# A change to a kernel

A Trainium2 kernel in raw Bass. Each change is traced through the code before it is run; then its result is given, and at the end why.

## The inputs

From the reference program:

~~~python
D_MODEL = 2048
BATCH = 1
SEQ = 256
DEPTH = 2
N_MIXERS = 2
N_RET_LAYERS = (DEPTH + 1) // 2
N_NSA_LAYERS = DEPTH // 2
EPS = 1e-6
NEG_INF = -1e30
FORCE_SCORE = 1e4
RET_HEADS = 8
RET_DK = D_MODEL // RET_HEADS
RET_DV = 2 * RET_DK
RET_QK_W = RET_HEADS * RET_DK
RET_V_W = RET_HEADS * RET_DV
RET_IN = 2 * RET_QK_W + 2 * RET_V_W
RET_CHUNK = 128
NSA_HEADS = 16
NSA_GROUPS = 4
NSA_REP = NSA_HEADS // NSA_GROUPS
NSA_DH = D_MODEL // NSA_HEADS
NSA_WIDTH = NSA_HEADS * NSA_DH
NSA_KV = NSA_GROUPS * NSA_DH
NSA_BRANCHES = 3
NSA_IN = NSA_WIDTH + 6 * NSA_KV + NSA_HEADS * NSA_BRANCHES + NSA_WIDTH
CMP_LEN = 32
CMP_STRIDE = 16
SLC_BLOCK = 64
TOP_N = 16
WINDOW = 512
Q_BLOCK = 128
kernel_name = "interleaved_retention_nsa_gated_hybrid"
_drawn_inputs = setup_inputs
def setup_inputs(seed: int = 0) -> dict:
    key = jax.random.key(seed)
    ks = jax.random.split(key, 14)
    nrm = lambda k, shape, scale: jax.random.normal(k, shape, jnp.float32) * scale
    return {
        "x": nrm(ks[0], (BATCH, SEQ, D_MODEL), 1.0),
        "norm_g": 1.0 + nrm(ks[1], (DEPTH, D_MODEL), 0.01),
        "ret_w_in": nrm(ks[2], (N_RET_LAYERS, D_MODEL, RET_IN), D_MODEL ** -0.5),
        "ret_w_out": nrm(ks[3], (N_RET_LAYERS, RET_V_W, D_MODEL), RET_V_W ** -0.5),
        "nsa_w_in": nrm(ks[4], (N_NSA_LAYERS, D_MODEL, NSA_IN), D_MODEL ** -0.5),
        "nsa_cmp_pos_k": nrm(ks[5], (N_NSA_LAYERS, CMP_LEN, NSA_DH), 0.1),
        "nsa_cmp_w1_k": nrm(ks[6], (N_NSA_LAYERS, CMP_LEN * NSA_DH, NSA_DH), (CMP_LEN * NSA_DH) ** -0.5),
        "nsa_cmp_w2_k": nrm(ks[7], (N_NSA_LAYERS, NSA_DH, NSA_DH), NSA_DH ** -0.5),
        "nsa_cmp_pos_v": nrm(ks[8], (N_NSA_LAYERS, CMP_LEN, NSA_DH), 0.1),
        "nsa_cmp_w1_v": nrm(ks[9], (N_NSA_LAYERS, CMP_LEN * NSA_DH, NSA_DH), (CMP_LEN * NSA_DH) ** -0.5),
        "nsa_cmp_w2_v": nrm(ks[10], (N_NSA_LAYERS, NSA_DH, NSA_DH), NSA_DH ** -0.5),
        "nsa_w_out": nrm(ks[11], (N_NSA_LAYERS, NSA_WIDTH, D_MODEL), NSA_WIDTH ** -0.5),
        "final_g": 1.0 + nrm(ks[12], (D_MODEL,), 0.01),
    }
def setup_inputs(seed=0):
    import zlib
    import numpy as np
    out = dict(_drawn_inputs(seed))
    spreads = {}
    factors = {'norm_g': 4.853, 'nsa_cmp_pos_k': 8.0, 'nsa_cmp_pos_v': 3.87, 'final_g': 5.806}
    for name, (base, spread) in spreads.items():
        noise = np.random.default_rng([zlib.crc32(name.encode()), seed]).standard_normal(out[name].shape)
        drawn = base * np.exp(spread * noise) if base else spread * noise
        out[name] = __import__('jax').numpy.asarray(drawn.astype(out[name].dtype))
    for name, factor in factors.items():
        out[name] = (out[name] * factor).astype(out[name].dtype)
    return out
~~~

## The kernel

This version passes the check below. Parts that the changes do not touch are left out, as marked.

~~~python
from contextlib import ExitStack
import concourse.bass as bass
from concourse import mybir
F32 = mybir.dt.float32
F32R = mybir.dt.float32r
ACT = mybir.ActivationFunctionType
ALU = mybir.AluOpType
AX = mybir.AxisListType
P = 128
EPS = 1e-6
COLS = 512
KPC = 4
RING = 4
BRANCHES = 3
CMP_LEN, CMP_STRIDE = 32, 16
RET_HEADS = 8
NSA_HEADS = 16
def known(n, value):
    return type(n) is int and n == value
def trunk(nc, x, norm_g, ret_w_in, ret_w_out, nsa_w_in, cmp_pos_k, cmp_w1_k, cmp_w2_k, cmp_pos_v,
          cmp_w1_v, cmp_w2_v, nsa_w_out, final_g, identity, decay, neg_slopes, distance,
          cmp_seen, out):
    _, S, D = x.shape
    TT = S // P
    KT = D // P
    H = RET_HEADS
    DK = D // H
    G = NSA_HEADS // 4
    R = NSA_HEADS // G
    DH = D // NSA_HEADS
    KV = G * DH
    NC = (S - CMP_LEN) // CMP_STRIDE + 1
    NG = NSA_HEADS * BRANCHES
    GATE_COL = D + 6 * KV
    Z_COL = GATE_COL + NG
    CG = D // COLS
    FULL = [(NC, NC + P), (2 * NC + P, 2 * NC + 3 * P)]
    CMP_AT = [0, NC + P]
    SCORES = 2 * NC + 3 * P
    assert TT == 2 and DK == 256 and KV == COLS and R * DH == COLS and CG == RING == KPC == 4
    ret_in = ret_w_in[0].rearrange("(k p) n -> p k n", p=P)
    ret_out = ret_w_out[0].rearrange("(k p) n -> p k n", p=P)
    nsa_in = nsa_w_in[0].rearrange("(k p) n -> p k n", p=P)
    nsa_out = nsa_w_out[0].rearrange("(k p) n -> p k n", p=P)
    x_rows = x[0].rearrange("(t p) d -> p t d", p=P)
    out_rows = out[0].rearrange("(t p) d -> p t d", p=P)
    with ExitStack() as ctx:
        def sb(name, shape, dt=F32):
            return ctx.enter_context(nc.sbuf_tensor(name, shape, dt))
        def sem(name):
            return ctx.enter_context(nc.semaphore(name))
# ... lines 52 to 61 left out
        low_part = [stage_row[:, i * S:(i + 1) * S] for i in range(3)]
        ksT = sb("ksT", [P, G, NC + S])
        kwT = sb("kwT", [P, G, S])
        vs = sb("vs", [P, TT, KV])
        vw = sb("vw", [P, TT, KV])
        ident = sb("ident", [P, P])
        dist = sb("dist", [P, SCORES])
        seen = sb("seen", [P, 1])
        slopes = sb("slopes", [P, NSA_HEADS])
        cols = sb("cols", [P, 96])
        gates = sb("gates", [P, TT, NG])
        vcmp = sb("vcmp", [NC, G * DH])
        sumsq = sb("sumsq", [P, TT, CG])
        meansq = sb("meansq", [P, TT])
        rstd = sb("rstd", [P, 3, TT])
        minus_half = sb("minus_half", [P, TT])
        bn6 = sb("bn6", [P, TT, 6])
        mv = sb("mv", [P, TT, 2])
# ... lines 80 to 87 left out
        with ExitStack() as first_layer:
            def early(name, shape, dt=F32):
                return first_layer.enter_context(nc.sbuf_tensor(name, shape, dt))
# ... lines 91 to 94 left out
            qT = early("qT", [P, 2, S])
            kT = early("kT", [P, 2, S])
            sT = early("sT", [P, 3 * P])
            sT_hi = early("sT_hi", [P, 3 * P], F32R)
            sT_lo = early("sT_lo", [P, 3 * P], F32R)
        y_sb = silu_gate
        arena = sb("arena", [P, 7616])
        def piece(at, *dims):
            n = 1
            for d in dims:
                n *= d
            v = arena[:, at:at + n]
            if len(dims) == 2:
                v = v.rearrange("p (a b) -> p a b", a=dims[0])
            if len(dims) == 3:
                v = v.rearrange("p (a b c) -> p a b c", a=dims[0], b=dims[1])
            return v
        w1 = piece(0, CMP_LEN, DH)
        rawT = piece(4096, G, S)
        window = piece(5120, CMP_LEN, G * NC)
        vw_row = vw[:, :, :].rearrange("p t n -> p (t n)")
        gate_w = vw_row[:, 0:KT * NG].rearrange("p (k n) -> p k n", k=KT)
        w2 = vw_row[:, KT * NG:KT * NG + DH]
        hidden = vw_row[:, KT * NG + DH:KT * NG + DH + G * NC]
        pT = piece(0, 2, 3, R * P)
        pTc = piece(3072, TT, R * P)
        silu_zT = piece(4096, R, S)
        y32 = silu_zT
        qhT = piece(5120, R, S)
        prob = piece(6144, 2, SCORES)
        v_now = piece(6144 + 2 * SCORES, 4, P)
        gatesT = arena[0:NG, 0:S]
        vc_now = arena[0:NC, 7488:7488 + DH]
        final_gain = piece(0, D)
        gained = w_raw[:, :, 0:TT, :]
        pair_banks = [[ctx.enter_context(nc.psum_tensor(f"acc{a}{t}", [P, COLS], F32)) for t in range(TT)] for a in range(2)]
        side = [ctx.enter_context(nc.psum_tensor(f"side{i}", [P, COLS], F32)) for i in range(4)]
        acc = pair_banks + [side[0:2]]
        parts = [pair_banks[m // 2][m % 2] for m in range(4)]
# ... lines 134 to 153 left out
        y_ready = sem("y_ready")
        yT_psum, yT_hi_done, yT_done = sem("yT_psum"), sem("yT_hi_done"), sem("yT_done")
        rstd_row_psum, rstd_row_ready = sem("rstd_row_psum"), sem("rstd_row_ready")
        window_ready, hid_psum, hid_ready, cmp_psum, cmp_ready = sem("window_ready"), sem("hid_psum"), sem("hid_ready"), sem("cmp_psum"), sem("cmp_ready")
        gw_hi, gw_done, gates_psum, gates_ready = sem("gw_hi"), sem("gw_done"), sem("gates_psum"), sem("gates_ready")
        gatesT_psum, gatesT_ready = sem("gatesT_psum"), sem("gatesT_ready")
        score_psum, score_read, negmax_ready, exp_done = sem("score_psum"), sem("score_read"), sem("negmax_ready"), sem("exp_done")
        recip_done, factor_done, prob_ready = sem("recip_done"), sem("factor_done"), sem("prob_ready")
        pT_psum, pT_ready, v_now_ready, pv_psum = sem("pT_psum"), sem("pT_ready"), sem("v_now_ready"), sem("pv_psum")
        zT_ready = sem("zT_ready")
        y32_done, nsa_hi_done, nsa_yT_done = sem("y32_done"), sem("nsa_hi_done"), sem("nsa_yT_done")
        last_tile0, last_added = sem("last_tile0"), sem("last_added")
        gained_done, final_dve, final_act = sem("gained_done"), sem("final_dve"), sem("final_act")
        RET_C = 16
        def ret_q(h):
            return 4 * h - 1 if not known(h, 0) else 0
        RET_TAIL_Q = 4 * H - 1
        KV_Q = RET_TAIL_Q + 1
        KV_COLS = [D + i * KV for i in range(4)] + [0, D + 4 * KV, D + 5 * KV]
        KV_GROUPS = len(KV_COLS)
        def nsa_q(g):
            return KV_Q + KV_GROUPS + 3 * g - (0 if known(g, 0) else 1)
        NSA_TAIL_Q = nsa_q(G - 1) + 2
        def nsa_chunks(g):
            return ["z"] * 4 + ([] if known(g, G - 1) else ["q"] * 4) + ([] if known(g, 0) else ["out"] * 4)
        def bank_free(pair, bank, uses):
            return acc_free[pair], 2 * uses - 1 + bank
        def ret_uses(h):
            return 4 * h - 2 if not known(h, 0) else 0
        RET_TAIL_USES = 4 * H - 2
        KV_T = {0: 0, 1: 1, 2: 2, 4: 3, 5: 4}
        KV_USES = RET_TAIL_USES + 2
        NSA_USES = (KV_USES + len(KV_T) + 1, KV_USES + len(KV_T))
        def nsa_uses(g):
            return tuple(u if known(g, 0) else u + 4 * g - 2 for u in NSA_USES)
        def z_at(g):
            return H + len(KV_T) + 2 * g
        SCORES_AFTER = ({0: (0, 1), 2: (0, 2), 4: (0, 3)},
# ... lines 192 to 194 left out
        PROBS_AFTER = ((0, 2, 4, 6), (2, 4, 6, 8), (1, 3, 5, 7), (0, 2, 4, 6))
        VALUES_IN = (7, 9, 8, 7)
        SILU_AT = (6, 6, 5, 6)
        def scored_before(g, c):
            return SCORES_AFTER[g].get(c - 1) if c else SCORES_AFTER[g - 1].get(11) if g else None
        FIRST_SCORES = 4 * KV_GROUPS - 3
        NSA_TAIL_USES = tuple(u + 3 for u in nsa_uses(G - 1))
        def out_projected(g):
            return chunk_done, 4 * nsa_q(g) + len(nsa_chunks(g))
        def group_yT(g):
            return last_group_yT if known(g, G - 1) else (yT_hi, yT_lo)
        def added(n, j):
            pair = j % 2
            return bank_free(pair, 1, (RET_TAIL_USES if n == 1 else NSA_TAIL_USES[pair]) + j // 2 + 1)
# ... lines 209 to 211 left out
            def chunk(q, s, halves):
                if not known(q, 0):
                    sp.wait_ge(lo_done, 4 * q + s - 3)
                for to, src in halves:
                    sp.dma_start(to, src).then_inc(raw_in[s], 16)
            def by_rows(s, w, k0, col):
                return [(w_raw[:, s, 2 * i:2 * i + 2, :], w[:, bass.ds(k0 + 2 * i, 2), bass.ds(col, COLS)]) for i in range(2)]
            def by_columns(s, w, k0, col_a, col_b):
                return [(w_raw[:, s, :, i * DK:(i + 1) * DK], w[:, k0:k0 + KPC, bass.ds(c, DK)]) for i, c in enumerate((col_a, col_b))]
            def ret_inputs(h):
                q = ret_q(h)
                for c in range(12):
                    s = c % RING
                    if c < 4:
                        if known(h, 0):
                            sp.dma_start(res[:, :, s * COLS:(s + 1) * COLS], x_rows[:, :, s * COLS:(s + 1) * COLS]).then_inc(x_in[s], 16)
                        chunk(q, s, by_columns(s, ret_in, KPC * s, h * DK, D + h * DK))
                    elif c < 8:
                        chunk(q + 1, s, by_rows(s, ret_in, KPC * s, 2 * D + h * COLS))
                    else:
                        chunk(q + 2, s, by_rows(s, ret_in, KPC * s, 4 * D + h * COLS))
            def outputs(q, w, head):
                for j in range(CG):
                    chunk(q, j, by_rows(j, w, head * KPC, j * COLS))
# ... lines 236 to 243 left out
            def sparse(g):
                for c, kind in enumerate(nsa_chunks(g)):
                    at, s = nsa_q(g) + c // RING, c % RING
                    if kind == "z":
                        chunk(at, s, by_rows(s, nsa_in, KPC * s, Z_COL + g * COLS))
                    elif kind == "q":
                        chunk(at, s, by_rows(s, nsa_in, KPC * s, g * COLS + COLS))
                    else:
                        chunk(at, s, by_rows(s, nsa_out, (g - 1) * KPC, s * COLS))
# ... lines 253 to 264 left out
        def _(pool):
# ... lines 266 to 274 left out
            def token_factor(n, tiles, step):
                pool.wait_ge(meansq_done, step + 1)
                pool.tensor_scalar(meansq[:, tiles], meansq[:, tiles], 1.0 / D, EPS, ALU.mult, ALU.add).then_inc(rstd_step, 1)
                pool.wait_ge(rstd_step, step + 1)
                pool.tensor_tensor(rstd[:, n, tiles], meansq[:, tiles], minus_half[:, tiles], ALU.pow).then_inc(rstd_done, 1)
            def head_factor(h):
                pool.wait_ge(mv_done, TT * h + TT)
                pool.tensor_tensor(head_rstd[:, :], mv[:, :, 1], eps[:, :], ALU.add).then_inc(head_rstd_step, 1)
                pool.wait_ge(head_rstd_step, h + 1)
                pool.tensor_tensor(head_rstd[:, :], head_rstd[:, :], minus_half[:, :], ALU.pow).then_inc(head_rstd_done, 1)
            token_factor(0, slice(0, TT), 0)
            head_factor(0)
            with pool.Fori(1, H) as h:
                head_factor(h)
            pool.wait_ge(yT_done, H)
            pool.dma_start(w1, cmp_w1_k[0].rearrange("(l d) n -> d l n", d=DH)).then_inc(w1_in, 16)
            pool.dma_start(w2[:, :], cmp_w2_k[0]).then_inc(w2_in, 16)
            pool.dma_start(gate_w, nsa_in[:, :, GATE_COL:GATE_COL + NG]).then_inc(w1_in, 16)
            token_factor(1, slice(0, TT), 1)
            pool.wait_ge(hid_psum, 1)
            pool.dma_start(w1, cmp_w1_v[0].rearrange("(l d) n -> d l n", d=DH)).then_inc(w1_in, 16)
            pool.wait_ge(cmp_psum, 1)
            pool.dma_start(w2[:, :], cmp_w2_v[0]).then_inc(w2_in, 16)
            def group_values(g):
                if not known(g, 0):
                    pool.wait_ge(pv_psum, g)
                for b, v in enumerate((vs, vw)):
                    pool.tensor_copy(v_now[:, 2 * b:2 * b + 2, :], v[:, :, bass.ds(g * DH, DH)])
                pool.tensor_copy(vc_now[:, :], vcmp[:, bass.ds(g * DH, DH)]).then_inc(v_now_ready, 1)
            pool.wait_ge(v_taken, 2)
            pool.wait_ge(cmp_ready, 2)
            group_values(0)
            with pool.Fori(1, G) as g:
                group_values(g)
            pool.wait_ge(pv_psum, G)
            pool.dma_start(final_gain, final_g.rearrange("(o d) -> o d", o=1).to_broadcast([P, D])).then_inc(gain_in, 16)
            for t in range(TT):
                token_factor(2, slice(t, t + 1), 2 + t)
        @block.scalar
        def _(act):
            def high(q, s):
                act.wait_ge(raw_in[s], 32 * q + 32)
                if not known(q, 0):
                    act.wait_ge(chunk_done, 4 * q + s - 3)
                act.copy(w_hi[:, s, :, :], w_raw[:, s, :, :]).then_inc(hi_done, 1)
            def ahead(q, c):
                high(q + (c + 3) // RING, (c + 3) % RING)
            def norm_high(layer, j):
                act.wait_ge(hT_psum, CG * layer + j + 1)
                if layer == 0 and j == 0:
                    act.wait_ge(cols_ready, 1)
                for i in range(KPC):
                    k = KPC * j + i
                    ins = act.activation(hT_hi[:, k, :], side[2 * (j % 2) + i // 2][:, (i % 2) * S:(i % 2 + 1) * S], ACT.Copy,
                                         scale=cols[:, KT * layer + k:KT * layer + k + 1])
                ins.then_inc(hT_hi_done, 1)
            def squares(n, j):
                if n == 0:
                    act.wait_ge(x_in[j], 16)
                    act.wait_ge(cols_psum, 2)
                else:
                    act.wait_ge(*added(n, j))
                if n or j:
                    act.wait_ge(squares_done, CG * n + j)
                for t in range(TT):
                    ins = act.activation(stage[:, t, :], res[:, t, j * COLS:(j + 1) * COLS], ACT.Square, accum_out=sumsq[:, t, j:j + 1])
                ins.then_inc(squares_done, 1)
# ... lines 342 to 347 left out
            for i in range(2):
                act.copy(w_hi[:, 0, 2 * i:2 * i + 2, :], w_raw[:, 0, 2 * i:2 * i + 2, :]).then_inc((first_hi, hi_done)[i], 1)
            norm_high(0, 1)
            high(0, 1)
            squares(0, 0)
            squares(0, 1)
            def take_low(at, chunk, first_two, which=range(4)):
                for m in which:
                    act.wait_ge(*((part_done, 3 * at + m + 1) if m < 3 else (chunk_done, chunk)))
                    if m == 3:
                        act.wait_ge(*bank_free(0, 0, first_two))
                    act.copy(low_part[m % 3], parts[m][:, S:2 * S]).then_inc(low_copied, 1)
            def high_yT(h):
                act.wait_ge(yT_psum, h + 1)
                to = last_head_yT[0] if known(h, H - 1) else yT_hi
                for i in range(2):
                    act.copy(to[:, 2 * i:2 * i + 2, :], side[2 + i][:, :].rearrange("p (a b) -> p a b", a=2)).then_inc(yT_hi_done, 1)
            def retention(h):
                first = known(h, 0)
                q = ret_q(h)
                n0 = 4 * q
                for c in range(12 if first else RET_C):
# ... lines 370 to 380 left out
                    if c == 6:
                        act.wait_ge(sT_masked, h + 1)
                        act.copy(sT_hi[:, :], sT[:, :]).then_inc(sT_hi_done, 1)
                    if c == 7:
                        act.wait_ge(chunk_done, n0 + 8)
# ... lines 386 to 412 left out
            def compress(n):
                act.wait_ge(hid_psum, n + 1)
                act.activation(hidden[:, :], side[2][:, 0:G * NC], ACT.Silu).then_inc(hid_ready, 1)
            def head_exps(g, r):
                u = R * g + r
                act.wait_ge(negmax_ready, u + 1)
                for b in range(2):
                    for t, (a, z) in enumerate(FULL):
                        act.activation(prob[:, b, a:z], prob[:, b, a:z], ACT.Exp, bias=negmax[:, t, b + 1:b + 2],
                                       accum_out=sums[:, t, b + 1:b + 2])
                for t, a in enumerate(CMP_AT):
                    ins = act.activation(prob[:, 0, a:a + NC], prob[:, 0, a:a + NC], ACT.Exp, bias=negmax[:, t, 0:1], accum_out=sums[:, t, 0:1])
                ins.then_inc(exp_done, 1)
            for c in range(4 * KV_GROUPS):
# ... lines 427 to 429 left out
                if c == 3:
                    act.wait_ge(rstd_row_psum, 1)
                    act.wait_ge(squares_done, 2 * CG)
                    act.copy(rstd_row, side[0][:, 0:S]).then_inc(rstd_row_ready, 1)
                if c % 4 == 3 and c // 4 in KV_T:
                    i = KV_T[c // 4]
                    take_low(H + i, 4 * KV_Q + c + 1, KV_USES + i + 1)
                if c in (5, 9):
                    compress(0 if c == 5 else 1)
                if c in (6, 10):
                    n = 0 if c == 6 else 1
                    act.wait_ge(cmp_psum, n + 1)
                    if n == 0:
                        act.copy(ksT[:, :, 0:NC], side[3][:, 0:G * NC].rearrange("p (g c) -> p g c", g=G)).then_inc(cmp_ready, 1)
                    else:
                        act.copy(vcmp[:, :], side[3][0:NC, :]).then_inc(cmp_ready, 1)
                if c == 16:
                    act.wait_ge(w1_in, 32)
                    act.copy(yT_hi[:, 0:3, :].rearrange("p a b -> p (a b)"), gate_w.rearrange("p a b -> p (a b)")).then_inc(gw_hi, 1)
                if c == 26:
                    act.wait_ge(gates_psum, 1)
                    for t in range(TT):
                        act.activation(gates[:, t, :], acc[0][1][:, t * NG:(t + 1) * NG], ACT.Sigmoid, scale=rstd[:, 1, t:t + 1]).then_inc(acc_free[0], 1)
                if c == FIRST_SCORES + 1:
                    head_exps(0, 0)
            def take_pT(g, r):
                act.wait_ge(pT_psum, R * g + r + 1)
                for b in range(2):
                    act.copy(pT[:, b, :, r * P:(r + 1) * P], side[b][:, 0:3 * P].rearrange("p (a b) -> p a b", a=3))
                    ins = act.copy(pTc[0:NC, b, r * P:(r + 1) * P], side[b][0:NC, 3 * P:4 * P])
                ins.then_inc(pT_ready, 1)
            def silu_z(g):
                act.wait_ge(scaled, z_at(g) - H + 1)
                act.activation(silu_zT, silu_zT, ACT.Silu).then_inc(zT_ready, 1)
            def high_y(g):
                if not known(g, 0) and not known(g, G - 1):
                    act.wait_ge(*out_projected(g))
                for t in range(TT):
                    tok = slice(t * P, (t + 1) * P)
                    act.wait_ge(y32_done, TT * g + t + 1)
                    act.copy(group_yT(g)[0][:, :, tok], y32[:, :, tok]).then_inc(nsa_hi_done, 1)
            def sparse(g):
                q = nsa_q(g)
                kinds = nsa_chunks(g)
                for c in range(len(kinds)):
                    taken = None
                    if c == 3:
                        taken = z_at(g), 4 * q + 4, nsa_uses(g)[0] + 1
                    if c == 7 and kinds[7] == "q":
                        taken = z_at(g) + 1, 4 * q + 8, nsa_uses(g)[0] + 2
                    if taken:
                        take_low(*taken, range(3))
                    else:
                        ahead(q, c)
                    if scored_before(g, c):
                        head_exps(*scored_before(g, c))
                    if taken:
                        take_low(*taken, range(3, 4))
                        ahead(q, c)
                    if c == SILU_AT[g]:
                        silu_z(g)
                    if c in PROBS_AFTER[g]:
                        take_pT(g, PROBS_AFTER[g].index(c))
                high_y(g)
# ... lines 494 to 509 left out
        def _(dve):
            def low(q, s):
                dve.wait_ge(hi_done, 4 * q + s + 1)
                dve.tensor_tensor(w_lo[:, s, :, :], w_raw[:, s, :, :], w_hi[:, s, :, :].bitcast(F32), ALU.subtract).then_inc(lo_done, 1)
            def ahead(q, c):
                low(q + (c + 3) // RING, (c + 3) % RING)
            def norm_low(layer, j):
                dve.wait_ge(hT_hi_done, CG * layer + j + 1)
                for i in range(KPC):
                    k = KPC * j + i
                    ins = dve.scalar_tensor_tensor(out=hT_lo[:, k, :], in0=side[2 * (j % 2) + i // 2][:, (i % 2) * S:(i % 2 + 1) * S],
                                                   scalar=cols[:, KT * layer + k:KT * layer + k + 1], in1=hT_hi[:, k, :].bitcast(F32),
                                                   op0=ALU.mult, op1=ALU.subtract)
                ins.then_inc(hT_done, 1)
            def mean_square(n):
                dve.wait_ge(squares_done, CG * n + CG)
                if n:
                    dve.wait_ge(rstd_done, n)
                dve.tensor_reduce(meansq[:, :], sumsq[:, :, :], AX.X, ALU.add).then_inc(meansq_done, 1)
            def add_residual(chunk, pair, j):
                dve.wait_ge(chunk_done, chunk + 1)
                for t in range(TT):
                    at = res[:, t, j * COLS:(j + 1) * COLS]
                    dve.tensor_tensor(at, acc[pair][t][:, :], at, ALU.add).then_inc(acc_free[pair], 1)
            def take_v(chunk, to):
                dve.wait_ge(chunk_done, chunk)
                for t in range(TT):
                    ins = dve.tensor_scalar(to[:, t, :], side[t][:, :], rstd[:, 1, t:t + 1], None, ALU.mult)
                ins.then_inc(v_taken, 1)
            def take_T(at, *to):
                for m in range(4):
                    dve.wait_ge(low_copied, 4 * at + m + 1)
                    dve.tensor_tensor(to[m], parts[m][:, 0:S], low_part[m % 3], ALU.add).then_inc(acc_free[m // 2], 1)
            def scale_T(to, uses, scale=1.0):
                row = bass.AP(rstd_row.tensor, rstd_row.offset, [rstd_row.ap[0], [0, 4], [1, S]])
                for pair in range(2):
                    dve.wait_ge(*bank_free(pair, 1, uses[pair]))
                dve.scalar_tensor_tensor(out=to, in0=to, scalar=scale, in1=row, op0=ALU.mult, op1=ALU.mult).then_inc(scaled, 1)
# ... lines 548 to 551 left out
            for i in range(2):
                dve.wait_ge((first_hi, hi_done)[i], 1)
                half = slice(2 * i, 2 * i + 2)
                dve.tensor_tensor(w_lo[:, 0, half, :], w_raw[:, 0, half, :], w_hi[:, 0, half, :].bitcast(F32), ALU.subtract).then_inc((first_lo, lo_done)[i], 1)
            dve.wait_ge(cols_psum, 2)
            dve.tensor_copy(cols[:, 2 * KT:96], acc[1][1][:, 0:2 * CMP_LEN]).then_inc(cols_ready, 1)
            norm_low(0, 1)
            low(0, 1)
            def head_stats(h):
                dve.wait_ge(o_psum, h + 1)
                for t in range(TT):
                    dve.bn_stats(bn6[:, t, :], side[t][:, :]).then_inc(stats_done, 1)
                dve.wait_ge(stats_done, TT * h + TT)
                if known(h, 0):
                    dve.wait_ge(table_loaded, 1)
                    dve.wait_ge(rstd_done, 1)
                dve.tensor_scalar(eps[:, :], meansq[:, :], EPS, None, ALU.mult)
                for t in range(TT):
                    dve.bn_aggr(mv[:, t, :], bn6[:, t, :]).then_inc(mv_done, 1)
            def head_y(h):
                dve.wait_ge(*bank_free(1, 1, ret_uses(h) + 2))
                dve.wait_ge(mv_done, TT * h + TT)
                for t in range(TT):
                    ins = dve.scalar_tensor_tensor(out=y_sb[:, t, :], in0=side[t][:, :], scalar=mv[:, t, 0:1], in1=silu_gate[:, t, :],
                                                   op0=ALU.subtract, op1=ALU.mult)
                ins.then_inc(side_read, 1)
            def low_yT(h):
                hi, lo = last_head_yT if known(h, H - 1) else (yT_hi, yT_lo)
                for i in range(2):
                    dve.wait_ge(yT_hi_done, 2 * h + i + 1)
                    ins = dve.tensor_tensor(lo[:, 2 * i:2 * i + 2, :], side[2 + i][:, :].rearrange("p (a b) -> p a b", a=2),
                                            hi[:, 2 * i:2 * i + 2, :].bitcast(F32), ALU.subtract)
                ins.then_inc(yT_done, 1)
            def retention(h):
                first = known(h, 0)
                q = ret_q(h)
                for c in range(12 if first else RET_C):
# ... lines 589 to 608 left out
                    if c == 6:
                        dve.wait_ge(sT_hi_done, h + 1)
                        dve.tensor_tensor(sT_lo[:, :], sT[:, :], sT_hi[:, :].bitcast(F32), ALU.subtract).then_inc(sT_ready, 1)
                    if c == 7:
                        for t in range(TT):
                            dve.wait_ge(v_hi_done, TT * h + t + 1)
                            dve.scalar_tensor_tensor(out=v_lo[:, t, :], in0=acc[0][t][:, :], scalar=rstd[:, 0, t:t + 1],
                                                     in1=v_hi[:, t, :].bitcast(F32), op0=ALU.mult, op1=ALU.subtract).then_inc(acc_free[0], 1)
                    if c == 8:
                        head_stats(h)
# ... lines 619 to 635 left out
            def make_window(n):
                dve.wait_ge(scaled, n + 1)
                if n == 0:
                    dve.wait_ge(cols_ready, 2)
                if n:
                    dve.wait_ge(hid_psum, n)
                pos = cols[:, 2 * KT + CMP_LEN * n:2 * KT + CMP_LEN * (n + 1)]
                for g in range(G):
                    base = rawT[:, g, 0:CMP_LEN]
                    raw_at = bass.AP(base.tensor, base.offset, [base.ap[0], [1, CMP_LEN], [CMP_STRIDE, NC]])
                    pos_at = bass.AP(pos.tensor, pos.offset, [pos.ap[0], [1, CMP_LEN], [0, NC]])
                    ins = dve.tensor_tensor(window[:, :, g * NC:(g + 1) * NC], raw_at, pos_at, ALU.add)
                ins.then_inc(window_ready, 1)
            def head_scores(g, r):
                u = R * g + r
                dve.wait_ge(score_psum, u + 1)
                slope = slopes[:, bass.ds(g * R + r, 1)]
                dve.scalar_tensor_tensor(out=prob[:, 0, :], in0=dist[:, :], scalar=slope, in1=side[2][:, 0:SCORES], op0=ALU.mult, op1=ALU.add)
                for a, z in FULL:
                    ins = dve.scalar_tensor_tensor(out=prob[:, 1, a:z], in0=dist[:, a:z], scalar=slope, in1=side[3][:, a:z], op0=ALU.mult, op1=ALU.add)
                ins.then_inc(score_read, 1)
                dve.wait_ge(score_read, u + 1)
                for t, (a, z) in enumerate(FULL):
                    dve.tensor_reduce(negmax[:, t, 1:3], prob[:, :, a:z], AX.X, ALU.max, negate=True)
                for t, a in enumerate(CMP_AT):
                    ins = dve.tensor_reduce(negmax[:, t, 0:1], prob[:, 0, a:a + NC], AX.X, ALU.max, negate=True)
                ins.then_inc(negmax_ready, 1)
            def head_probs(g, r):
                u = R * g + r
                dve.wait_ge(exp_done, u + 1)
                dve.reciprocal(sums[:, :, :], sums[:, :, :]).then_inc(recip_done, 1)
                dve.wait_ge(recip_done, u + 1)
                dve.tensor_tensor(factor[:, :, :], sums[:, :, :], gates[:, :, bass.ds(g * R * BRANCHES + r * BRANCHES, BRANCHES)], ALU.mult).then_inc(factor_done, 1)
                dve.wait_ge(factor_done, u + 1)
                for b in range(2):
                    for t, (a, z) in enumerate(FULL):
                        dve.tensor_scalar(prob[:, b, a:z], prob[:, b, a:z], factor[:, t, b + 1:b + 2], None, ALU.mult)
                for t, a in enumerate(CMP_AT):
                    ins = dve.tensor_scalar(prob[:, 0, a:a + NC], prob[:, 0, a:a + NC], factor[:, t, 0:1], None, ALU.mult)
                ins.then_inc(prob_ready, 1)
            for c in range(4 * KV_GROUPS):
# ... lines 677 to 685 left out
                if c in (3, 7, 11, 19, 23):
# ... lines 687 to 690 left out
                    if c == 19:
                        dve.wait_ge(hid_psum, 2)
                    i = KV_T[c // 4]
                    to = (rawT, rawT, ksT[:, :, NC:NC + S], qhT, kwT[:, :, :])[i]
                    take_T(H + i, *(to[:, m, :] for m in range(4)))
                    scale_T(to, (KV_USES + i + 1, KV_USES + i + 1), float(DH) ** -0.5 if c == 19 else 1.0)
                if c in (4, 8):
                    make_window(c // 4 - 1)
                if c == 15:
                    take_v(n, vs)
                if c == 17:
                    dve.wait_ge(gw_hi, 1)
                    dve.tensor_tensor(yT_lo[:, 0:3, :].rearrange("p a b -> p (a b)"), gate_w.rearrange("p a b -> p (a b)"),
                                      yT_hi[:, 0:3, :].rearrange("p a b -> p (a b)").bitcast(F32), ALU.subtract).then_inc(gw_done, 1)
                if c == 25:
                    dve.wait_ge(gatesT_psum, 1)
                    dve.tensor_copy(gatesT, acc[0][0][0:NG, 0:S]).then_inc(gatesT_ready, 1)
                if c == 27:
                    dve.wait_ge(*bank_free(0, 1, NSA_USES[0]))
                    cmp_gates = gates[:, 0, 0:NG:BRANCHES]
                    dve.tensor_scalar(cmp_gates, cmp_gates, seen[:, 0:1], None, ALU.mult).then_inc(gates_ready, 1)
                    dve.wait_ge(gates_ready, 1)
                    head_probs(0, 0)
                    take_v(n, vw)
            def combine(g):
                dve.wait_ge(zT_ready, g + 1)
                dve.wait_ge(pv_psum, g + 1)
                for t in range(TT):
                    dve.tensor_tensor(y32[:, :, t * P:(t + 1) * P], side[2 + t][:, :].rearrange("p (a b) -> p a b", a=R),
                                      silu_zT[:, :, t * P:(t + 1) * P], ALU.mult).then_inc(y32_done, 1)
            def low_y(g):
                hi, lo = group_yT(g)
                for t in range(TT):
                    tok = slice(t * P, (t + 1) * P)
                    dve.wait_ge(nsa_hi_done, TT * g + t + 1)
                    dve.tensor_tensor(lo[:, :, tok], y32[:, :, tok], hi[:, :, tok].bitcast(F32), ALU.subtract).then_inc(nsa_yT_done, 1)
            def sparse(g):
                q = nsa_q(g)
                u0, u1 = nsa_uses(g)
                kinds = nsa_chunks(g)
                for c, kind in enumerate(kinds):
                    scored = scored_before(g, c)
                    taken = c == 3 or (c == 7 and kind == "q")
                    if scored:
                        head_scores(*scored)
                    if taken:
                        to = silu_zT if c == 3 else qhT
                        take_T(z_at(g) + c // 4, *(to[:, m, :] for m in range(4)))
                    else:
                        ahead(q, c)
                    if c == VALUES_IN[g]:
                        combine(g)
                        if g == G - 1:
                            low_y(g)
                    if kind == "out":
                        add_residual(4 * q + c, c % 2, c % 4)
                    if scored:
                        head_probs(*scored)
                    if taken:
                        ahead(q, c)
                    if c == 4:
                        scale_T(silu_zT, (u0 + 1, u1 + 1))
                    if c == 7 and kind == "q":
                        scale_T(qhT, (u0 + 2, u1 + 2), float(DH) ** -0.5)
                if g < G - 1:
                    low_y(g)
            for g in range(G):
# ... lines 758 to 787 left out
        def _(pe):
# ... lines 789 to 808 left out
            def in_chunk(q, c, banks, free):
                s = c % RING
                chunk(q, s, hT_hi, hT_lo, KPC * s, banks, s == 0, s == RING - 1, free if s == 0 else None)
# ... lines 812 to 833 left out
            def out_chunk(q, j, uses, hi=yT_hi, lo=yT_lo, tile_ready=None, between=None, tile0_done=None):
                pair = j % 2
                chunk(q, j, hi, lo, 0, acc[pair], True, True, lambda t: bank_free(pair, t, uses), tile_ready, between, tile0_done)
# ... lines 837 to 849 left out
            def transpose_tiles(src, banks):
                for i in range(4):
                    for t in range(TT):
                        at = (i % 2) * S + t * P
                        ins = pe.transpose(side[banks[i // 2]][:, at:at + P], src[:, t, i * P:(i + 1) * P], ident[:, :])
                return ins
# ... lines 856 to 909 left out
            def transpose_y(h):
                pe.wait_ge(y_ready, h + 1)
                transpose_tiles(y_sb, (2, 3)).then_inc(yT_psum, 1)
            retention(0)
            with pe.Fori(1, H - 1) as h:
                retention(h)
            retention(H - 1)
# ... lines 917 to 923 left out
            def head_scores(g, r):
                u = R * g + r
                if not known(u, 0):
                    pe.wait_ge(score_read, u)
                if r == 0:
                    if known(g, 0):
                        pe.wait_ge(cmp_ready, 2)
                        pe.wait_ge(scaled, len(KV_T))
                    else:
                        pe.wait_ge(scaled, z_at(g) - H)
                        pe.wait_ge(y32_done, TT * g)
                for b, (keysT, extra) in enumerate(((ksT, NC), (kwT, 0))):
                    keys = keysT[:, bass.ds(g, 1), :].rearrange("p a b -> p (a b)")
                    for t, (a, z) in enumerate(FULL):
                        ins = pe.matmul(side[2 + b][:, a - extra:z], qhT[:, r, t * P:(t + 1) * P], keys[:, 0:z - a + extra], start=True, stop=True)
                ins.then_inc(score_psum, 1)
            for c in range(4 * KV_GROUPS):
# ... lines 941 to 955 left out
                if c in (5, 9):
# ... lines 957 to 959 left out
                    for l in range(CMP_LEN):
                        ins = pe.matmul(side[2][:, 0:G * NC], w1[:, l, :], window[:, l, :], start=(l == 0), stop=(l == CMP_LEN - 1))
                    ins.then_inc(hid_psum, 1)
                if c in (6, 10):
                    n = c // 4 - 1
                    pe.wait_ge(hid_ready, n + 1)
                    pe.wait_ge(w2_in, 16 * n + 16)
                    if n == 0:
                        pe.matmul(side[3][:, 0:G * NC], w2[:, :], hidden[:, :], start=True, stop=True).then_inc(cmp_psum, 1)
                    else:
                        pe.wait_ge(cmp_ready, 1)
                        for g in range(G):
                            ins = pe.matmul(side[3][0:NC, g * DH:(g + 1) * DH], hidden[:, g * NC:(g + 1) * NC], w2[:, :], start=True, stop=True)
                        ins.then_inc(cmp_psum, 1)
                if c == 24:
# ... lines 975 to 978 left out
                    for k in range(KT):
                        w = slice(k * NG, k * NG + P)
                        o = acc[0][0][:, 0:S]
                        pe.matmul(o, ghi[:, w], hT_hi[:, k, :], start=(k == 0), stop=False)
                        pe.matmul(o, ghi[:, w], hT_lo[:, k, :], start=False, stop=False)
                        ins = pe.matmul(o, glo[:, w], hT_hi[:, k, :], start=False, stop=(k == KT - 1))
                    ins.then_inc(gatesT_psum, 1)
                if c == FIRST_SCORES:
# ... lines 987 to 991 left out
            def transpose_probs(g, r):
                u = R * g + r
                pe.wait_ge(prob_ready, u + 1)
                if known(u, 0):
                    pe.wait_ge(v_taken, 2)
                else:
                    pe.wait_ge(pT_ready, u)
                for b in range(2):
                    for i, at in enumerate((FULL[0][0], FULL[1][0], FULL[1][0] + P)):
                        pe.transpose(side[b][:, i * P:(i + 1) * P], prob[:, b, at:at + P], ident[:, :])
                    ins = pe.transpose(side[b][0:NC, 3 * P:4 * P], prob[:, 0, CMP_AT[b]:CMP_AT[b] + NC], ident[:, :])
                ins.then_inc(pT_psum, 1)
            def weighted_values(g):
                pe.wait_ge(pT_ready, R * g + R)
                pe.wait_ge(v_now_ready, g + 1)
                pe.wait_ge(score_read, R * g + R)
                for t, tiles in enumerate((((0, 0),), ((1, 0), (2, 1)))):
                    first = True
                    for b in range(2):
                        for tile, keys in tiles:
                            pe.matmul(side[2 + t][:, :], v_now[:, 2 * b + keys, :], pT[:, b, tile, :], start=first, stop=False)
                            first = False
                    ins = pe.matmul(side[2 + t][:, :], vc_now[:, :], pTc[0:NC, t, :], start=False, stop=True)
                ins.then_inc(pv_psum, 1)
            def sparse(g):
                q = nsa_q(g)
                u0, u1 = nsa_uses(g)
                for c, kind in enumerate(nsa_chunks(g)):
                    step = (lambda: weighted_values(g)) if c == VALUES_IN[g] else None
                    if kind == "z":
                        chunk_T(q, c, (u0, u1))
                    elif kind == "q":
                        chunk_T(q + 1, c, (u0 + 1, u1 + 1), step)
                    else:
                        j = c % 4
                        uses = (u0, u1)[j % 2] + (1 if g == G - 1 else 2) + j // 2
                        if j == 0:
                            pe.wait_ge(nsa_yT_done, TT * g)
                        out_chunk(q + c // 4, j, uses, between=step)
                    if c in PROBS_AFTER[g]:
                        transpose_probs(g, PROBS_AFTER[g].index(c))
                    if c in SCORES_AFTER[g]:
                        head_scores(*SCORES_AFTER[g][c])
# ... lines 1035 to 1039 left out
_INS = ["x", "norm_g", "ret_w_in", "ret_w_out", "nsa_w_in", "nsa_cmp_pos_k", "nsa_cmp_w1_k", "nsa_cmp_w2_k",
        "nsa_cmp_pos_v", "nsa_cmp_w1_v", "nsa_cmp_w2_v", "nsa_w_out", "final_g"]
def shape_constants(S, NC):
    import numpy as np
    p = np.arange(P)
# ... lines 1045 to 1050 left out
    def masked(d):
        return np.where(d >= 0, d, far)
# ... lines 1053 to 1065 left out
def kernel(**inputs):
# ... lines 1067 to 1073 left out
    S = given["x"].shape[1]
    given.update(shape_constants(S, (S - CMP_LEN) // CMP_STRIDE + 1))
    for name, a in given.items():
        arrays[f"in_{name}"] = a
        args.append(nc.dram_tensor(f"in_{name}", a.shape, _mybir.dt.from_np(a.dtype), kind="ExternalInput").ap())
    args.append(nc.dram_tensor("out_0", given["x"].shape, _mybir.dt.float32, kind="ExternalOutput").ap())
# ... lines 1080 to 1083 left out
~~~

## The check

Each version is built for the chip and then run in the instruction-level simulator with its race detector on. The run must end, and the outputs must be finite and agree with the reference within bounds. A version can fail by a data race, a semaphore race, a deadlock, NaN or inf, wrong values, a read of memory that it has not written, or a refusal by the build. The simulator fills memory that was never written with NaN and refuses most reads of bytes that still belong to an earlier tile.

## Change 1, to the kernel above

~~~diff
--- before.py
+++ after.py
@@ -37,6 +37,8 @@
     FULL = [(NC, NC + P), (2 * NC + P, 2 * NC + 3 * P)]
     CMP_AT = [0, NC + P]
     SCORES = 2 * NC + 3 * P
+    SECOND, THIRD = slice(32, 32 + NC), slice(64, 64 + NC)
+    STACK = 64 + NC
     assert TT == 2 and DK == 256 and KV == COLS and R * DH == COLS and CG == RING == KPC == 4
     ret_in = ret_w_in[0].rearrange("(k p) n -> p k n", p=P)
     ret_out = ret_w_out[0].rearrange("(k p) n -> p k n", p=P)
@@ -70,7 +72,7 @@
         slopes = sb("slopes", [P, NSA_HEADS])
         cols = sb("cols", [P, 96])
         gates = sb("gates", [P, TT, NG])
-        vcmp = sb("vcmp", [NC, G * DH])
+        vcmp = sb("vcmp", [STACK, G * DH], F32R)
         sumsq = sb("sumsq", [P, TT, CG])
         meansq = sb("meansq", [P, TT])
         rstd = sb("rstd", [P, 3, TT])
@@ -98,7 +100,10 @@
             sT_hi = early("sT_hi", [P, 3 * P], F32R)
             sT_lo = early("sT_lo", [P, 3 * P], F32R)
         y_sb = silu_gate
-        arena = sb("arena", [P, 7616])
+        with ExitStack() as sparse_part:
+            sparse_part.enter_context(nc.sbuf_tensor("pT_place", [P, 2 * 3 * R * P], F32))
+            pTc = sparse_part.enter_context(nc.sbuf_tensor("pTc", [P, TT, R * P], F32R))
+        arena = sb("arena", [P, 7488])
         def piece(at, *dims):
             n = 1
             for d in dims:
@@ -117,14 +122,12 @@
         w2 = vw_row[:, KT * NG:KT * NG + DH]
         hidden = vw_row[:, KT * NG + DH:KT * NG + DH + G * NC]
         pT = piece(0, 2, 3, R * P)
-        pTc = piece(3072, TT, R * P)
         silu_zT = piece(4096, R, S)
         y32 = silu_zT
         qhT = piece(5120, R, S)
         prob = piece(6144, 2, SCORES)
         v_now = piece(6144 + 2 * SCORES, 4, P)
         gatesT = arena[0:NG, 0:S]
-        vc_now = arena[0:NC, 7488:7488 + DH]
         final_gain = piece(0, D)
         gained = w_raw[:, :, 0:TT, :]
         pair_banks = [[ctx.enter_context(nc.psum_tensor(f"acc{a}{t}", [P, COLS], F32)) for t in range(TT)] for a in range(2)]
@@ -157,6 +160,8 @@
         window_ready, hid_psum, hid_ready, cmp_psum, cmp_ready = sem("window_ready"), sem("hid_psum"), sem("hid_ready"), sem("cmp_psum"), sem("cmp_ready")
         gw_hi, gw_done, gates_psum, gates_ready = sem("gw_hi"), sem("gw_done"), sem("gates_psum"), sem("gates_ready")
         gatesT_psum, gatesT_ready = sem("gatesT_psum"), sem("gatesT_ready")
+        stack_empty, vcmp_hi, pTc_hi = sem("stack_empty"), sem("vcmp_hi"), sem("pTc_hi")
+        pTc_ready = sem("pTc_ready")
         score_psum, score_read, negmax_ready, exp_done = sem("score_psum"), sem("score_read"), sem("negmax_ready"), sem("exp_done")
         recip_done, factor_done, prob_ready = sem("recip_done"), sem("factor_done"), sem("prob_ready")
         pT_psum, pT_ready, v_now_ready, pv_psum = sem("pT_psum"), sem("pT_ready"), sem("v_now_ready"), sem("pv_psum")
@@ -295,14 +300,17 @@
             pool.dma_start(w1, cmp_w1_v[0].rearrange("(l d) n -> d l n", d=DH)).then_inc(w1_in, 16)
             pool.wait_ge(cmp_psum, 1)
             pool.dma_start(w2[:, :], cmp_w2_v[0]).then_inc(w2_in, 16)
+            pool.memset(vcmp[:, :].bitcast(F32), 0.0).then_inc(stack_empty, 1)
+            pool.wait_ge(hid_psum, 2)
+            pool.memset(pTc[0:STACK, :, :].bitcast(F32), 0.0).then_inc(stack_empty, 1)
             def group_values(g):
                 if not known(g, 0):
                     pool.wait_ge(pv_psum, g)
                 for b, v in enumerate((vs, vw)):
-                    pool.tensor_copy(v_now[:, 2 * b:2 * b + 2, :], v[:, :, bass.ds(g * DH, DH)])
-                pool.tensor_copy(vc_now[:, :], vcmp[:, bass.ds(g * DH, DH)]).then_inc(v_now_ready, 1)
+                    ins = pool.tensor_copy(v_now[:, 2 * b:2 * b + 2, :], v[:, :, bass.ds(g * DH, DH)])
+                ins.then_inc(v_now_ready, 1)
             pool.wait_ge(v_taken, 2)
-            pool.wait_ge(cmp_ready, 2)
+            pool.wait_ge(hid_psum, 2)
             group_values(0)
             with pool.Fori(1, G) as g:
                 group_values(g)
@@ -442,7 +450,9 @@
                     if n == 0:
                         act.copy(ksT[:, :, 0:NC], side[3][:, 0:G * NC].rearrange("p (g c) -> p g c", g=G)).then_inc(cmp_ready, 1)
                     else:
-                        act.copy(vcmp[:, :], side[3][0:NC, :]).then_inc(cmp_ready, 1)
+                        act.wait_ge(stack_empty, 1)
+                        act.copy(vcmp[0:NC, :], side[3][0:NC, :])
+                        act.copy(vcmp[SECOND, :], side[3][0:NC, :]).then_inc(vcmp_hi, 1)
                 if c == 16:
                     act.wait_ge(w1_in, 32)
                     act.copy(yT_hi[:, 0:3, :].rearrange("p a b -> p (a b)"), gate_w.rearrange("p a b -> p (a b)")).then_inc(gw_hi, 1)
@@ -454,9 +464,17 @@
                     head_exps(0, 0)
             def take_pT(g, r):
                 act.wait_ge(pT_psum, R * g + r + 1)
+                now = slice(r * P, (r + 1) * P)
+                if known(g, 0) and r == 0:
+                    act.wait_ge(stack_empty, 2)
                 for b in range(2):
-                    act.copy(pT[:, b, :, r * P:(r + 1) * P], side[b][:, 0:3 * P].rearrange("p (a b) -> p a b", a=3))
-                    ins = act.copy(pTc[0:NC, b, r * P:(r + 1) * P], side[b][0:NC, 3 * P:4 * P])
+                    ins = act.copy(pTc[0:NC, b, now], side[b][0:NC, 3 * P:4 * P])
+                ins.then_inc(pTc_hi, 1)
+                for b in range(2):
+                    if b:
+                        act.wait_ge(pTc_hi, R * g + r + 1)
+                        act.copy(pTc[THIRD, :, now], pTc[0:NC, :, now].bitcast(F32))
+                    ins = act.copy(pT[:, b, :, now], side[b][:, 0:3 * P].rearrange("p (a b) -> p a b", a=3))
                 ins.then_inc(pT_ready, 1)
             def silu_z(g):
                 act.wait_ge(scaled, z_at(g) - H + 1)
@@ -696,6 +714,9 @@
                     scale_T(to, (KV_USES + i + 1, KV_USES + i + 1), float(DH) ** -0.5 if c == 19 else 1.0)
                 if c in (4, 8):
                     make_window(c // 4 - 1)
+                if c == 10:
+                    dve.wait_ge(vcmp_hi, 1)
+                    dve.tensor_tensor(vcmp[THIRD, :], side[3][0:NC, :], vcmp[0:NC, :].bitcast(F32), ALU.subtract).then_inc(cmp_ready, 1)
                 if c == 15:
                     take_v(n, vs)
                 if c == 17:
@@ -712,6 +733,12 @@
                     dve.wait_ge(gates_ready, 1)
                     head_probs(0, 0)
                     take_v(n, vw)
+            def low_pTc(g, r):
+                dve.wait_ge(pT_ready, R * g + r + 1)
+                now = slice(r * P, (r + 1) * P)
+                for b in range(2):
+                    ins = dve.tensor_tensor(pTc[SECOND, b, now], side[b][0:NC, 3 * P:4 * P], pTc[0:NC, b, now].bitcast(F32), ALU.subtract)
+                ins.then_inc(pTc_ready, 1)
             def combine(g):
                 dve.wait_ge(zT_ready, g + 1)
                 dve.wait_ge(pv_psum, g + 1)
@@ -731,6 +758,8 @@
                 for c, kind in enumerate(kinds):
                     scored = scored_before(g, c)
                     taken = c == 3 or (c == 7 and kind == "q")
+                    if c - 1 in PROBS_AFTER[g]:
+                        low_pTc(g, PROBS_AFTER[g].index(c - 1))
                     if scored:
                         head_scores(*scored)
                     if taken:
@@ -996,6 +1025,7 @@
                     pe.wait_ge(v_taken, 2)
                 else:
                     pe.wait_ge(pT_ready, u)
+                    pe.wait_ge(pTc_ready, u)
                 for b in range(2):
                     for i, at in enumerate((FULL[0][0], FULL[1][0], FULL[1][0] + P)):
                         pe.transpose(side[b][:, i * P:(i + 1) * P], prob[:, b, at:at + P], ident[:, :])
@@ -1003,6 +1033,7 @@
                 ins.then_inc(pT_psum, 1)
             def weighted_values(g):
                 pe.wait_ge(pT_ready, R * g + R)
+                pe.wait_ge(pTc_ready, R * g + R)
                 pe.wait_ge(v_now_ready, g + 1)
                 pe.wait_ge(score_read, R * g + R)
                 for t, tiles in enumerate((((0, 0),), ((1, 0), (2, 1)))):
@@ -1011,7 +1042,7 @@
                         for tile, keys in tiles:
                             pe.matmul(side[2 + t][:, :], v_now[:, 2 * b + keys, :], pT[:, b, tile, :], start=first, stop=False)
                             first = False
-                    ins = pe.matmul(side[2 + t][:, :], vc_now[:, :], pTc[0:NC, t, :], start=False, stop=True)
+                    ins = pe.matmul(side[2 + t][:, :], vcmp[:, g * DH:(g + 1) * DH], pTc[0:STACK, t, :], start=False, stop=True)
                 ins.then_inc(pv_psum, 1)
             def sparse(g):
                 q = nsa_q(g)
~~~

### Trace

1. The hunks in order.
- Constants: NC=15, so SECOND=32:47, THIRD=64:79, STACK=79.
- `vcmp` goes from [15,512] F32 to [79,512] F32R.
- `pT_place` and `pTc` (F32R) are allocated and released just before `arena`, which shrinks from 7616 to 7488.
- The arena views `pTc` and `vc_now` go.
- New semaphores: `stack_empty`, `vcmp_hi`, `pTc_hi`, `pTc_ready`.
- Pool: two memsets; `vc_now` copy removed; the wait on `cmp_ready` 2 becomes `hid_psum` 2.
- Scalar, c==10: two copies of side[3] into `vcmp`.
- Scalar, `take_pT`: hi copies first, then the `pT` copies, with a copy into THIRD between them.
- Vector, c==10: low part of `vcmp`, which now makes the second `cmp_ready`.
- Vector: `low_pTc`, called at c-1 in PROBS_AFTER.
- Tensor: waits on `pTc_ready`; the last matmul of each half uses `vcmp` and `pTc[0:STACK]`.

2. Addresses. `pT_place` holds 2*3*512=3072 words, so `pTc` follows at words 3072..4096 of the place that `arena` then takes. This assumes scoped allocation returns the space, which the existing `first_layer` block followed by `arena` also relies on. `pT` ends at 3072 and `silu_zT` starts at 4096, so `pTc` fits between. `v_now` starts at 6144+828=6972 and ends at 7484, within 7488. `window` ends at 5120+1920=7040. `vcmp` keeps 2048 bytes per partition, and the arena loses 512 bytes. Space closes.

3. Algebra of the stack. `vcmp` rows 0:15 and 32:47 hold the high part, rows 64:79 the low part. `pTc` rows 0:15 hold high, 32:47 low, 64:79 high. The contraction gives hi·hi + hi·lo + lo·hi. Rows 15:32 and 47:64 must be finite in both: `pool.memset(vcmp...)` covers all 79 rows and the second memset covers `pTc[0:STACK]`. Dropping lo·lo is the split used for the gates too, so values should stay close.

4. Does the `pTc` memset clobber live bytes? Words 3072..4096 are `w1[:, 24:32, :]`. The last readers are the second compress matmuls, which end with `ins.then_inc(hid_psum, 1)` to 2. Pool runs `pool.wait_ge(hid_psum, 2)` before this memset. The DMA that loaded the second `w1` landed before those matmuls could read it. `gatesT` (words 0..256) and `final_gain` (0..2048) do not reach 3072. Closed.

5. `vcmp` at c==10. Pool clears it, `stack_empty` becomes 1, and Scalar passes `act.wait_ge(stack_empty, 1)` before both copies. Could the second memset satisfy this wait first? Both are on the Pool queue, and the Trainium skill's page on TensorE states that each Q7 keeps strict FIFO, so the first completes first. The second copy increments `vcmp_hi`; Scalar is FIFO, so the first copy is finished as well. Vector then reads side[3] and `vcmp[0:NC]` and writes THIRD. The two engines therefore do not meet in the bank.

6. `cmp_ready` now has two incrementers. The first comes from Scalar at c==6. Tensor waits for 1 before the second compressed matmuls. Vector's increment follows `vcmp_hi`, which follows `cmp_psum` 2, which follows that very wait. The value 1 can only come from Scalar. The wait for 2 in `head_scores(0, 0)` now covers Scalar's and Vector's reads of side[3] before it is overwritten, and all rows of `vcmp` before `weighted_values`.

7. Can Vector at c==10 stall in a cycle? It needs Scalar c==10, which needs `cmp_psum` 2 and the Pool memset. The memset follows `cmp_psum` 1 and the `w2` DMA issue. Tensor's chunk 10 needs low data issued by Vector at c=7 (c+3), already passed. `compress(1)` at c=9 needs `window_ready` 2 from Vector c=8. Nothing there needs Vector's c=11. Parts of the loop heads are left out; the printed lookahead shows no back edge.

8. Pool's dropped `cmp_ready` 2. `group_values(0)` writes `v_now` over words 6972..7484, and `window` lives up to 7040. The window's second reading ends at `hid_psum` 2, which is awaited. The `vcmp` read that needed `cmp_ready` is gone. Pool's `ins` is the second copy; each core does its share of the first before the second, so `v_now_ready` covers both.

9. `take_pT` by hand, g=0, r=0. `pT_psum` 1, then `stack_empty` 2, then the two hi copies with `pTc_hi` 1. At b=0, `pT` is copied. At b=1 `act.wait_ge(pTc_hi, R * g + r + 1)` waits for 1, then THIRD is copied from rows 0:15, then `pT` with `pT_ready` 1. The read after write on one engine has its semaphore. For g=2, r=1 the wait is 10, the tenth call. For g=3, r=3 it is 16. Counts agree.

10. `low_pTc` against side[0] and side[1]. It waits for `pT_ready`, so Scalar has finished with both banks. The next transposes wait for both `pe.wait_ge(pT_ready, u)` and `pe.wait_ge(pTc_ready, u)`, so Tensor does not write a bank still being read. The next `take_pT` follows those transposes. No collision remains.

11. Reuse of `pTc` columns in the next group. `weighted_values(g)` precedes group g+1's transposes on the in-order Tensor queue. The next `pT_psum` therefore follows the reading of the old columns, and Scalar and Vector both write behind it. Vector's old read of the hi rows is covered by `pTc_ready`.

12. Does placing `low_pTc` at the start of c deadlock? It needs transposes issued after chunk c-1, and those need `head_probs` of that head. Group 0: scores are handled at Vector c=1,3,5; transposes after 0,2,4,6; lows at 1,3,5,7. At c=3, `low_pTc(0,1)` needs `prob_ready` 2 from c=1, done. At c=7, `low_pTc(0,3)` needs c=5, done, and Tensor is inside chunk 7 at `weighted_values` waiting for `pTc_ready` 4, which this call gives before `combine`.

13. Groups 1 to 3. Lows fall at 3,5,7,9, then 2,4,6,8, then 1,3,5,7, all inside 12, 12 and 8 chunks. Those with g=1, 2 and 3 depend on a score schedule that is left out, as are `chunk` and `chunk_T`. Transposes after chunk c-1 must already have their probabilities, by the spacing of group 0. At g=1, c=9 the transpose comes after output chunk 8; Vector's `add_residual` at c=8 does not wait for it. At g=3, c=7 the low part comes before `combine` and `low_y`. Scalar issues the matching `take_pT` at c-1 in every group. No cycle is seen.

14. Operand legality. Start partitions are 0, 32 and 64. Both Vector subtractions have one PSUM and one SBUF input, so the quadrant hang for two SBUF inputs does not apply. Pool touches only SBUF. The matmul has 79 contraction rows, 128 stationary columns and 512 outputs, which is one bank. Both operands are F32R, and the data rows are written as F32R. The zeros come through a `bitcast(F32)` memset; whether the builder objects to that writer is not settled by the printed lines, and the Trainium skill does not say.

15. Weighing. No certain fault was met. The riskiest new access is Tensor's read of all 79 rows of `pTc`, written by Pool, Scalar and Vector; `pe.wait_ge(pTc_ready, R * g + R)`, behind `pT_ready` and `stack_empty` 2, closes it. Residual doubt is a build refusal over the F32R memset, then the unseen score schedule. The forecast is a pass.

Verdict before the run: it passes the check (chance of passing: 79 in 100).

### Result

The version passed the check. It also gave the right result on a Trainium2 chip.

## Why change 1 passed

A near version failed with a data race:

~~~text
PsumBankConflict: PSUM bank conflict (core 0): DVE READ(side3) and the earlier Activation READ(side3) both use PSUM bank 7, partitions 0-31, and nothing orders them: the earlier instruction is Activation instruction #312 and engine DVE is only synchronized with Activation instructions through #311.
Prior Instruction I-1206 : ACT TensorCopy out=[dt.float32r@vcmp_set+16384:[[512, 15], [1, 512]]] in=[dt.float32@side3_set:[[512, 15], [1, 512]]]  update:S[cmp_ready]++1
[cut]
~~~

From that version to this one:

~~~diff
--- before.py
+++ after.py
@@ -452,6 +452,6 @@
                     else:
                         act.wait_ge(stack_empty, 1)
-                        act.copy(vcmp[0:NC, :], side[3][0:NC, :]).then_inc(vcmp_hi, 1)
-                        act.copy(vcmp[SECOND, :], side[3][0:NC, :]).then_inc(cmp_ready, 1)
+                        act.copy(vcmp[0:NC, :], side[3][0:NC, :])
+                        act.copy(vcmp[SECOND, :], side[3][0:NC, :]).then_inc(vcmp_hi, 1)
                 if c == 16:
                     act.wait_ge(w1_in, 32)
@@ -472,5 +472,7 @@
                 ins.then_inc(pTc_hi, 1)
                 for b in range(2):
-                    act.copy(pTc[THIRD, b, now], side[b][0:NC, 3 * P:4 * P])
+                    if b:
+                        act.wait_ge(pTc_hi, R * g + r + 1)
+                        act.copy(pTc[THIRD, :, now], pTc[0:NC, :, now].bitcast(F32))
                     ins = act.copy(pT[:, b, :, now], side[b][:, 0:3 * P].rearrange("p (a b) -> p a b", a=3))
                 ins.then_inc(pT_ready, 1)
@@ -733,5 +735,5 @@
                     take_v(n, vw)
             def low_pTc(g, r):
-                dve.wait_ge(pTc_hi, R * g + r + 1)
+                dve.wait_ge(pT_ready, R * g + r + 1)
                 now = slice(r * P, (r + 1) * P)
                 for b in range(2):
@@ -757,4 +759,6 @@
                     scored = scored_before(g, c)
                     taken = c == 3 or (c == 7 and kind == "q")
+                    if c - 1 in PROBS_AFTER[g]:
+                        low_pTc(g, PROBS_AFTER[g].index(c - 1))
                     if scored:
                         head_scores(*scored)
@@ -774,6 +778,4 @@
                     if taken:
                         ahead(q, c)
-                    if c in PROBS_AFTER[g]:
-                        low_pTc(g, PROBS_AFTER[g].index(c))
                     if c == 4:
                         scale_T(silu_zT, (u0 + 1, u1 + 1))
@@ -955,5 +957,5 @@
                 if r == 0:
                     if known(g, 0):
-                        pe.wait_ge(cmp_ready, 3)
+                        pe.wait_ge(cmp_ready, 2)
                         pe.wait_ge(scaled, len(KV_T))
                     else:
~~~

The place most easily broken is side[3] at c == 10, which Scalar reads twice and Vector once. Scalar issues `act.copy(vcmp[0:NC, :], side[3][0:NC, :])`, then `act.copy(vcmp[SECOND, :], side[3][0:NC, :]).then_inc(vcmp_hi, 1)`. Vector waits `dve.wait_ge(vcmp_hi, 1)` before its subtraction reads side[3]. With the increment on the second copy, both Scalar reads have ended.

In the near version the increment stood on the first copy and the second raised `cmp_ready`. The message's prior instruction I-1206 fits: it updates `cmp_ready`, and its output offset 16384 is 32 rows of 512, the SECOND rows. Vector was synchronized only through Scalar #311, while the conflicting read was #312, in bank 7, partitions 0-31. Vector's increment now supplies the second `cmp_ready`, so Tensor waits for 2 instead of 3.

The deciding rule is in the message and in the Trainium skill's page on PSUM: two engines must be ordered in one bank and quadrant even when both read. That page measured Scalar reads with Vector reads colliding on trn2. The near version was not run on a chip by anything printed; this version gave the right result there.

The trace in hindsight. Step 5 decided it: it put `vcmp_hi` on the second copy and concluded that the engines "do not meet in the bank", which is exactly what the near version broke. Step 6 recounted `cmp_ready` correctly as 2. Step 15 named the 79-row `pTc` read as the riskiest access instead; its ordering holds too. The pass settles the doubt of step 14 about the `bitcast(F32)` memset and the allocation that step 2 assumed. Steps 7 and 13 rested partly on left-out lines, step 13 arguing from the spacing of group 0; the finished run settles that no deadlock occurs there.

To carry over. To be sure when a change makes a second engine read a PSUM bank that another engine reads more than once, check that its wait covers the last of those reads, for example because the semaphore is raised by that read or by a later compute instruction of that engine, since read against read in one bank and quadrant also collides.
